# A change to a kernel

A Trainium2 kernel in raw Bass. Each change is traced through the code before it is run; then its result is given, and at the end why.

## The inputs

From the reference program:

~~~python
D_MODEL = 1024
BATCH = 1
SEQ = 1024
DEPTH = 2
DEC_BATCH = 8
DEC_SEQ = 16
PAST_LEN = 2048
CHUNK = 64
N_MIXERS = 2
N_CONV_LAYERS = (DEPTH + 1) // 2
N_HGRN_LAYERS = DEPTH // 2
CONV_K = 31
HG_HEADS = 8
HG_DK = D_MODEL // HG_HEADS
HG_DV = D_MODEL // HG_HEADS
HG_BLOCK = 16
D_FF = 2816
FFN_K = 3
EPS = 1e-6
kernel_name = 'hybrid_conformer_hgrn2_stream_step'
_drawn_inputs = setup_inputs
def setup_inputs(seed: int = 0) -> dict:
    key = jax.random.key(seed)
    ks = iter(jax.random.split(key, 32))
    def nrm(shape, scale):
        return jax.random.normal(next(ks), shape, jnp.float32) * scale
    D, F = D_MODEL, D_FF
    NC, NH = N_CONV_LAYERS, N_HGRN_LAYERS
    return {
        'x_prompt': nrm((BATCH, SEQ, D), 1.0),
        'x_sample': nrm((DEC_BATCH, DEC_SEQ, D), 1.0),
        'cache_conv': nrm((NC, DEC_BATCH, CONV_K - 1, D), 0.5),
        'state_hgrn': nrm((NH, DEC_BATCH, HG_HEADS, HG_DK, HG_DV), 0.5),
        'cache_ffn': nrm((DEPTH, DEC_BATCH, FFN_K - 1, 2 * F), 1.0),
        'norm_mix_w': 1.0 + nrm((DEPTH, D), 0.02),
        'norm_ffn_w': 1.0 + nrm((DEPTH, D), 0.02),
        'norm_final_w': 1.0 + nrm((D,), 0.02),
        'cv_w_pw1': nrm((NC, D, 2 * D), D ** -0.5),
        'cv_b_pw1': nrm((NC, 2 * D), 0.02),
        'cv_w_dw': nrm((NC, CONV_K, D), CONV_K ** -0.5),
        'cv_b_dw': nrm((NC, D), 0.02),
        'cv_ln_g': 1.0 + nrm((NC, D), 0.02),
        'cv_ln_b': nrm((NC, D), 0.02),
        'cv_w_pw2': nrm((NC, D, D), D ** -0.5),
        'cv_b_pw2': nrm((NC, D), 0.02),
        'hg_w_in': nrm((NH, D, 4 * D), D ** -0.5),
        'hg_lb_logits': nrm((NH, D), 0.5),
        'hg_norm_w': 1.0 + nrm((NH, D), 0.02),
        'hg_w_o': nrm((NH, D, D), D ** -0.5),
        'ff_w_up': nrm((DEPTH, D, 2 * F), D ** -0.5),
        'ff_b_up': nrm((DEPTH, 2 * F), 0.02),
        'ff_w_dw': nrm((DEPTH, FFN_K, 2 * F), FFN_K ** -0.5),
        'ff_b_dw': nrm((DEPTH, 2 * F), 0.02),
        'ff_w_down': nrm((DEPTH, F, D), F ** -0.5),
        'ff_b_down': nrm((DEPTH, D), 0.02),
    }
def setup_inputs(seed=0):
    import zlib
    import numpy as np
    out = dict(_drawn_inputs(seed))
    spreads = {}
    factors = {'norm_final_w': 8.2,
     'cv_ln_g': 2.974,
     'cv_ln_b': 3.327,
     'hg_norm_w': 22.359,
     'cv_b_pw2': 2.715,
     'ff_b_dw': 3.55,
     'ff_b_down': 2.781}
    for name, (base, spread) in spreads.items():
        noise = np.random.default_rng([zlib.crc32(name.encode()), seed]).standard_normal(out[name].shape)
        drawn = base * np.exp(spread * noise) if base else spread * noise
        out[name] = __import__('jax').numpy.asarray(drawn.astype(out[name].dtype))
    for name, factor in factors.items():
        out[name] = (out[name] * factor).astype(out[name].dtype)
    return out
~~~

## The kernel

This version passes the check below. Parts that the changes do not touch are left out, as marked.

~~~python
from contextlib import ExitStack
import concourse.bass as bass
from concourse import mybir
ALU = mybir.AluOpType
ACT = mybir.ActivationFunctionType
F32 = mybir.dt.float32
F32R = mybir.dt.float32r
U8 = mybir.dt.uint8
P = 128
D = 1024
SEQ = 1024
NB, NS = 8, 16
T = SEQ + NB * NS
# ... lines 14 to 29 left out
TCH = T // P
PCH = SEQ // P
# ... lines 32 to 87 left out
for _h in range(HEADS):
    SMALLS += [("SUM", _h - 1), ("VT", _h), ("L0", _h)] if _h else [("L0", _h), ("VT", _h)]
    SMALLS += [(f"L{_l}", _h) for _l in range(1, LEVELS)]
    SMALLS += [(_n, _h) for _n in ("KT", "DS", "NS", "O")]
SMALLS += [("SUM", HEADS - 1)]
def up_stored(layer, i, half):
    at = 0 if i == 0 and half == 0 else 6 * (i // 2) + (2 * (i % 2) + 1 if half else 2 if i % 2 else -2)
# ... lines 95 to 102 left out
NARROW = ("SUM", "L5", "L7", "NS")
# ... lines 104 to 112 left out
        self.sem, self.n, self.i, self.per = sem, 0, 0, 0
# ... lines 114 to 119 left out
        self.i, self.per, self.start = i, per, self.n
# ... lines 121 to 124 left out
def build(nc, d_w, d_x, d_par, d_taps, d_ffp, d_fhist, d_chist, d_state, d_const, d_mask,
          o_y, o_convp, o_convs, o_hgp, o_hgs, o_ffn):
    with ExitStack() as ctx:
# ... lines 128 to 147 left out
        def over(name, at, shape, dt=F32):
# ... lines 149 to 162 left out
        GS = over("GS", XH_AT + GS_AT, [P, NB * NS])
        OPS = over("OPS", W_AT, [P, RING, 1024], F32R)
        RAW = [over("RAW0", XH_AT + RAW0_AT, [P, 2, 1024]), over("RAW1", X_AT + 4 * T, [P, 2, 1024])]
        U = over("U", XH_AT + U_AT, [P, 2, 2 + SEQ + NB * (2 + NS)])
        C = over("C", X_AT + KD * T - 2 * (SEQ + NB * (2 + NS)), [P, 2, SEQ + NB * (2 + NS)])
# ... lines 168 to 176 left out
        HGA = sb("HGA", [P, ARENA_F])
        at = [0]
# ... lines 179 to 197 left out
        at[0] = squares_at
        CSQ = cut(3, T, of=HGA)
        CACC = WT_FLAT[:, 2 * BLK * SW:2 * BLK * SW + T]
        at[0] = 4 * T
# ... lines 202 to 206 left out
        EXT = 2 + SEQ + NB * (2 + NS)
        CE = EXT - 2
        at[0] = 3 * T
        DIAG = cut(T)
        at[0] = XB_LOW
# ... lines 212 to 214 left out
        at[0] = 2 * (ARENA_F // 2) - 2 * T
# ... lines 216 to 219 left out
        at[0] = 10 * T
        SQ = cut(2, T)
        ACC = cut(T)
        at[0] = 0
# ... lines 224 to 231 left out
        KT = cut(TCH, P, of=HGA)
# ... lines 233 to 235 left out
        ST = cut(PCH, P, of=HGA)
        VM = cut(NB, P, of=HGA)
# ... lines 238 to 240 left out
        T1, NT2, NT3, B11, B21, B22, T4 = 3, 2, 4, 0, 1, 5, 6
        IN_X = {(T4, 1): 0, (T1, 2): 1, (B22, 2): 2, (NT2, 2): 3}
        XL_AT = KD * T
        IN_XH = {(NT3, 2): (XL_AT, 1), (T4, 2): (XL_AT + T, 2), (B11, 2): (XL_AT + 2 * T, 3),
                 (B21, 2): (XL_AT + 3 * T, 4), (T1, 3): (FREE_AT, 4), (B11, 3): (XL_AT + 4 * T, 5),
                 (B21, 3): (FREE_AT + T, 5), (B22, 3): (XL_AT + 5 * T, 6), (NT2, 3): (FREE_AT + 2 * T, 6),
                 (NT3, 3): (XL_AT + 6 * T, 7), (T4, 3): (XL_AT + 7 * T, KD)}
        BACK_AT = [RAW0_AT] + [IN_XH[sp][0] for sp in ((B11, 2), (B11, 3), (B21, 2), (B21, 3), (NT2, 3), (T1, 3), (NT3, 2))]
# ... lines 249 to 275 left out
        HIGHS = [(s, p) for p in range(2) for s in (B11, B21, NT2, T1, NT3, B22, T4)]
        HIGHS += [(T1, 2), (NT2, 2), (B22, 2), (NT3, 2), (B11, 2), (T4, 2), (B21, 2), (B11, 3)]
        HIGHS += [(B21, 3), (T1, 3), (NT2, 3), (NT3, 3), (T4, 3), (B22, 3)]
        LOWS = [(s, p) for p in range(2) for s in (B11, B21, NT2, T1, NT3, B22, T4)]
        LOWS += [(T1, 2), (NT2, 2), (NT3, 2), (B22, 2), (B11, 2), (T4, 2), (B21, 2), (B11, 3)]
        LOWS += [(B21, 3), (NT2, 3), (T1, 3), (NT3, 3), (B22, 3), (T4, 3)]
# ... lines 282 to 291 left out
        BANKS = ctx.enter_context(nc.psum_tensor("BANKS", [P, 8, 512], F32))
# ... lines 293 to 304 left out
        def small(what):
            p = small_place(what)
            return FLAT[:, SMALL_AT[p]:SMALL_AT[p] + (SEQ if p else T)]
# ... lines 308 to 311 left out
        def chunk(what, c):
            return small(what)[:, c * P:(c + 1) * P]
# ... lines 314 to 391 left out
        def third(k):
            return slice(k * CW, (k + 1) * CW)
# ... lines 394 to 420 left out
        def blocks(eng, c):
            for q in range(4):
                own = slice(q * BLK, (q + 1) * BLK)
# ... lines 424 to 429 left out
        def _(sp):
# ... lines 431 to 438 left out
            def ffn(layer, u0):
# ... lines 440 to 464 left out
                done(B21)
# ... lines 466 to 494 left out
            for m in range(KD):
                u, cols = U_WO + m, slice(m * P, (m + 1) * P)
# ... lines 497 to 508 left out
        def _(pool):
# ... lines 510 to 524 left out
            def square(q0, m, sq=SQ, acc=ACC):
                pool.wait_ge(sq_rdy, q0 + m + 1)
                a = sq[:, m % sq.shape[1], :]
                if m == 0:
                    nc.gpsimd.tensor_copy(acc, a).then_inc(sq_add, 1)
                else:
                    pool.wait_ge(sq_add, q0 + m)
                    nc.gpsimd.tensor_tensor(acc, acc, a, ALU.add).then_inc(sq_add, 1)
# ... lines 533 to 545 left out
            def up_first(i, layer):
                for s, b in ((B11, 0), (B21, 1)):
# ... lines 548 to 567 left out
            def ffn(layer, u0, t0, q0):
                square(q0, KD - 2, SQ_IN, ACC_IN)
                up_first(0, layer)
                up_one(0, layer, t0)
                up_rest(0, layer, lambda: square(q0, KD - 1, SQ_IN, ACC_IN))
# ... lines 573 to 617 left out
            for m in range(KD - 2):
                split(U_PW2 + 2 + m)
                square(Q_F0, m, SQ_IN, ACC_IN)
            ffn(0, U_F0, T_F0, Q_F0)
            split(U_HG)
            for m in range(KD - 3):
                square(Q_HG, m)
            split(U_HG + 1)
            for m in range(KD - 3, KD):
                square(Q_HG, m)
            for u in range(U_HG + 2, U_WO + 2):
                split(u)
            for m in range(KD - 2):
                split(U_WO + 2 + m)
                square(Q_F1, m, SQ_IN, ACC_IN)
            ffn(1, U_F1, T_F1, Q_F1)
            for m in range(KD - 2):
                square(Q_FIN, m)
# ... lines 636 to 642 left out
        def _(pe):
# ... lines 644 to 646 left out
            def product(n, parts, lows=None, hand_over=False, between=None):
                last = len(parts) - 1
                for k, (wh, wl, xh, xl) in enumerate(parts):
# ... lines 650 to 653 left out
                    for q, (w, x) in enumerate(((wh, xh), (wh, xl), (wl, xh))):
                        for c in range(NCH):
                            ins = nc.tensor.matmul(ps_bank(n, c), w, x[:, third(c)],
                                                   start=(k == 0 and q == 0), stop=(k == last and q == 2),
                                                   skip_group_check=between is not None)
# ... lines 659 to 677 left out
            def ffn(layer, t0, u0, m0, q0, last=None):
                def product_part(i, s, pairs):
                    r = PRODUCTS * (layer * FT + i) + s
                    w, out = op(r), region(i, s)
                    for p in pairs:
# ... lines 683 to 685 left out
                        for q, (a, b) in enumerate(((0, 0), (0, 1), (1, 0))):
                            for c in range(2):
                                cols = slice(c * SUB, (c + 1) * SUB)
                                ins = nc.tensor.matmul(out[:, cols], w[:, a, p, :], x[:, b, cols],
                                                       start=s in OPENS and p == 0 and q == 0,
                                                       stop=p == PAIRS - 1 and q == 2, skip_group_check=True)
                    if p == PAIRS - 1:
                        ins.then_inc(up_done, 1)
                def ready(i, s):
# ... lines 695 to 703 left out
                    elif s == B21:
# ... lines 705 to 752 left out
            def convolved(c, g0=0, g1=BLK):
# ... lines 754 to 758 left out
                for g in range(g0, g1):
# ... lines 760 to 763 left out
                    for t in range(2):
                        blocks_of = XT[t][:, g, :].rearrange("p (r b) -> p r b", r=1).broadcast_to([P, times, COLS])
                        ins = nc.tensor.matmul(out, WT[:, g, t, :], blocks_of, start=t == 0, stop=t == 1,
                                               skip_group_check=True)
# ... lines 768 to 775 left out
            def mean(k, c):
# ... lines 777 to 781 left out
                ins = nc.tensor.matmul(ps_bank(T_MEAN, c), NEG_MEAN, (MSUM if k < EARLY else X[:, k, :])[:, third(c)],
                                       start=k < EARLY, stop=k == KD - 1, skip_group_check=True)
# ... lines 784 to 840 left out
            def variance(c):
                if c == 0:
                    free_slot(T_VAR)
                for p in range(KD // 2):
                    pe.wait_ge(pair_rdy, KD // 2 * c + p + 1)
                    for t in range(NCH):
                        ins = nc.tensor.matmul(ps_bank(T_VAR, c)[:, t * P:(t + 1) * P],
                                               LSQ[:, KD * c + 2 * p, t * P:(t + 1) * P], ONES,
                                               start=p == 0 and t == 0, stop=p == KD // 2 - 1 and t == NCH - 1,
                                               skip_group_check=True)
# ... lines 851 to 871 left out
            def ln_row(j, c, k):
# ... lines 873 to 875 left out
                for q, (w, x) in enumerate(((wh, XH), (wh, XL), (wl, XH))):
                    ins = nc.tensor.matmul(ps_bank(T_PW2 + j, c), w, x[:, k, third(c)],
                                           start=(k == 0 and q == 0), stop=(k == KD - 1 and q == 2),
                                           skip_group_check=True)
# ... lines 880 to 883 left out
                        ln_row(j, c, k)
            for j in range(2):
                for k in range(KD):
                    ins = ln_row(j, NCH - 1, k)
                ins.then_inc(ps_full, 1 if j else T_PW2 + 1 - T_MEAN)
            for m in range(2, KD):
                big(T_PW2 + m, U_PW2 + m, hand_over=m == KD - 1)
            ffn(0, T_F0, U_F0, M_F0, Q_F0)
            def part(what, h, k0, k1, lows=None):
                a = big_no(what, h)
                s = (U_HG + a) % 2
                if k0 == 0:
                    pe.wait_ge(w_split, U_HG + a + 1)
                    if (what, h) == ("F", 0):
                        emptied(pe, T_HG - 2)
                    elif (what, h) == ("Q", 0):
                        emptied(pe, T_HG - 1)
                    else:
                        pe.wait_ge(a_free, a)
                for k in range(k0, k1):
                    if lows is not None:
                        pe.wait_ge(x_lo, lows + k + 1)
                    wh, wl = WH[:, s, k * P:(k + 1) * P], WL[:, s, k * P:(k + 1) * P]
                    for q, (w, x) in enumerate(((wh, XH), (wh, XL), (wl, XH))):
                        for c in range(NCH):
                            ins = nc.tensor.matmul(big_place(what, h)[:, c, :], w, x[:, k, third(c)],
                                                   start=(k == 0 and q == 0), stop=(k == KD - 1 and q == 2),
                                                   skip_group_check=True)
                if k1 == KD:
                    ins.then_inc(a_full, 1)
            def first_values():
                a = big_no("V", 0)
                s = (U_HG + a) % 2
                pe.wait_ge(w_split, U_HG + a + 1)
                for c in range(NCH):
                    if c < NCH - 1:
                        pe.wait_ge(bank_read, c + 1)
                    else:
                        emptied_big(pe, "F", 0)
                    for k in range(KD):
                        wh, wl = WH[:, s, k * P:(k + 1) * P], WL[:, s, k * P:(k + 1) * P]
                        for q, (w, x) in enumerate(((wh, XH), (wh, XL), (wl, XH))):
                            ins = nc.tensor.matmul(big_place("V", 0)[:, c, :], w, x[:, k, third(c)],
                                                   start=(k == 0 and q == 0), stop=(k == KD - 1 and q == 2))
                ins.then_inc(a_full, 1)
            def take(what, h):
                n = small_rank(what, h)
                if n:
                    pe.wait_ge(s_free[small_place(what)], n)
                elif small_place(what):
                    pe.wait_ge(mb_free, M_HG + 3)
                else:
                    emptied_big(pe, "Q", 0)
            def scores(l, h):
                if l == 0:
                    emptied_big(pe, "Q", h)
                pe.wait_ge(kq, h * (LEVELS + 1) + l + 1)
                what = f"L{l}"
                take(what, h)
                for c in range(TCH if l < STREAM_LEVELS else PCH):
                    a = slice(c * P, (c + 1) * P)
                    ins = nc.tensor.matmul(chunk(what, c), KRS[h % 2][:, a], QFS[h % 2][:, a], start=True, stop=True)
                ins.then_inc(s_full, 1)
            def values(h):
                emptied_big(pe, "V", h)
                take("VT", h)
                if h:
                    stream_sums()
                for c in range(TCH):
                    ins = nc.tensor.transpose(chunk("VT", c), VF[:, c, :], IDENT)
                ins.then_inc(s_full, 1)
            def stream_sums():
                nc.tensor.matmul(STREAM_SUMS, ONES, OSQ[:, PCH, :], start=True, stop=True)
            def keys(h):
                pe.wait_ge(kq, (h + 1) * (LEVELS + 1))
                take("KT", h)
                for c in range(TCH):
                    ins = nc.tensor.transpose(chunk("KT", c), KRS[h % 2][:, c * P:(c + 1) * P], IDENT)
                ins.then_inc(s_full, 1)
            def stream_states(h):
# ... lines 964 to 972 stand in the diff
                for c in range(PCH):
                    ins = nc.tensor.matmul(chunk("DS", c), KT[:, c, :], VT[:, c, :], start=True, stop=True)
                ins.then_inc(s_full, 1)
            def outputs(h):
                emptied_small(pe, "DS", h)
                pe.wait_ge(state_in, 16 * (h + 1))
                take("O", h)
                q = QFS[h % 2]
                for c in range(TCH):
                    nc.tensor.matmul(chunk("O", c), VT[:, c, :], SC[:, c, :], start=True, stop=c in (0, PCH))
                    if 0 < c < PCH:
                        nc.tensor.matmul(chunk("O", c), ST[:, c - 1, :], q[:, c * P:(c + 1) * P],
                                         start=False, stop=True)
                for b in range(NB):
                    a = PCH * P + b * NS
                    ins = nc.tensor.matmul(chunk("O", PCH)[:, b * NS:(b + 1) * NS], SIN[:, b, :],
                                           q[:, a:a + NS], start=False, stop=True, skip_group_check=True)
                ins.then_inc(s_full, 1)
            def sums(h):
                pe.wait_ge(osq_rdy, h + 1)
                take("SUM", h)
                if h == HEADS - 1:
                    emptied_small(pe, "O", h)
                    stream_sums()
                squares = OSQ.rearrange("p c t -> p (c t)")
                for a in range(0, SEQ, 512):
                    ins = nc.tensor.matmul(small("SUM")[:, a:a + 512], ONES, squares[:, a:a + 512], start=True, stop=True)
                ins.then_inc(s_full, 1)
            part("F", 0, 0, KD, lows=P_HG)
            part("Q", 0, 0, 5)
            stats(M_HG, Q_HG)
            part("Q", 0, 5, KD)
            first_values()
            scores(0, 0)
            part("G", 0, 0, 3)
            values(0)
            part("G", 0, 3, 6)
            scores(1, 0)
            part("G", 0, 6, KD)
            for h in range(HEADS - 2):
                if h:
                    part("G", h, 0, 2)
                    sums(h - 1)
                    part("G", h, 2, 3)
                    values(h)
                    part("G", h, 3, 4)
                    scores(0, h)
                    part("G", h, 4, 6)
                    scores(1, h)
                    part("G", h, 6, KD)
                scores(2, h)
                part("V", h + 1, 0, 3)
                scores(3, h)
                part("V", h + 1, 3, 6)
                scores(4, h)
                part("V", h + 1, 6, KD)
                scores(5, h)
                part("F", h + 1, 0, 3)
                scores(6, h)
                part("F", h + 1, 3, KD)
                scores(7, h)
                part("Q", h + 1, 0, 2)
                keys(h)
                part("Q", h + 1, 2, 4)
                state_steps(h)
                stream_states(h)
                part("Q", h + 1, 4, KD)
                outputs(h)
            h = HEADS - 2
            part("V", h + 1, 0, 2)
            sums(h - 1)
            part("V", h + 1, 2, 3)
            values(h)
            part("V", h + 1, 3, 4)
            scores(0, h)
            part("V", h + 1, 4, 6)
            scores(1, h)
            part("V", h + 1, 6, KD)
            scores(2, h)
            part("F", h + 1, 0, 3)
# ... lines 1053 to 1093 left out
            def projected(m, k0, k1):
# ... lines 1095 to 1105 left out
                for k in range(k0, k1):
# ... lines 1107 to 1109 left out
                    for q, (w, x) in enumerate(((wh, XH), (wh, XL), (wl, XH))):
                        for c in range(NCH):
                            ins = nc.tensor.matmul(ps_bank(T_HG + m, c), w, x[:, k, third(c)],
                                                   start=(k == 0 and q == 0), stop=(k == KD - 1 and q == 2),
                                                   skip_group_check=True)
# ... lines 1115 to 1136 left out
            def fin_sum(c):
# ... lines 1138 to 1140 left out
                for squares in (ACC, SQ[:, 1, :]):
                    if squares is not ACC:
                        pe.wait_ge(last_sq, c + 1)
                    for t in range(NCH):
                        a = c * CW + t * P
                        ins = nc.tensor.matmul(MB[:, c % 2, t * P:(t + 1) * P], squares[:, a:a + P], ONES,
                                               start=squares is ACC and t == 0,
                                               stop=squares is not ACC and t == NCH - 1, skip_group_check=True)
# ... lines 1149 to 1171 left out
        def _(act):
# ... lines 1173 to 1211 left out
            def history_out(c):
                act.wait_ge(glu_done, c + 1)
                act.dma_start(o_convs[c], streams(c)[:, :, NS:NS + HIST]).then_inc(cache_out[c % 3], 16)
# ... lines 1215 to 1238 left out
            def new_streams(c):
                act.wait_ge(stmp_rdy, TOEPLITZ.index(c) + 1)
                A(X[:, c, SEQ:T].rearrange("p (b s) -> p b s", b=NB), STMP[:, :, 0:NS], ACT.Copy).then_inc(str_rdy, 1)
# ... lines 1242 to 1305 left out
                return lambda m: emptied(act, t - KD + m)
            def ffn(layer, t0, m0, q0, gain, late):
                def keep(m):
                    act.dma_start(XKEPT[m], X[:, m, :]).then_inc(res_kept[m // 2], 16)
                def square(m):
                    if m:
                        act.wait_ge(sq_add, q0 + m)
                    A(SQ_IN[:, 0, :], X[:, m, :], ACT.Square).then_inc(sq_rdy, 1)
                def freed(s, p):
                    if (s, p) == (B22, 2):
                        act.wait_ge(xb_lo, low_no(layer, T4, 1))
                        act.wait_ge(res_kept[1], 32 * (layer + 1))
                    elif (s, p) in IN_XH:
                        k = IN_XH[s, p][1]
                        full(act, t0 - 1) if k == KD else act.wait_ge(x_used, late + k)
                def scaled(p):
                    freed(B22, p)
                    A(whole(B22, p), half(2 * p + 1, 1), ACT.Identity, scale=PAR[:, gain, 2 * p + 1:2 * p + 2]
                      ).then_inc(xb_y, 1)
                def high(s, p):
                    freed(s, p)
                    out, g = xb(s, p)[:, 0, :], PAR[:, gain, 2 * p:2 * p + 1]
                    if s == B11:
                        ins = A(out, half(2 * p, 0), ACT.Identity, scale=g)
                    elif s == B21:
                        ins = A(out, half(2 * p + 1, 0), ACT.Identity, scale=PAR[:, gain, 2 * p + 1:2 * p + 2])
                    elif s == B22:
                        act.wait_ge(xb_y, layer * PAIRS + p + 1)
                        ins = A(out, whole(s, p), ACT.Identity)
                    else:
                        act.wait_ge(xb_sum, sum_no(layer, s, p))
                        ins = A(out, whole(s, p), ACT.Identity, scale=g) if s == T1 else A(out, whole(s, p), ACT.Identity)
                    ins.then_inc(xb_hi, 1)
                def cast(i, s):
                    gi = layer * FT + i
                    r = PRODUCTS * gi + s
                    if i == 0 and s < RING:
                        act.wait_ge(w_split, U_F1 if layer else U_F0)
                        if s in (0, 5):
                            full(act, t0 - 2)
                        elif s in (2, 3):
                            full(act, t0 - 1)
                    else:
                        act.wait_ge(up_done, r - RING + 1)
                    if s in (B11, B21, T4):
                        act.wait_ge(up_raw[i % 2], 32 * (gi // 2 + 1))
                        source = raw(i, 1, 1) if s == T4 else raw(i, 0, s)
                    else:
                        n, t = {NT2: (2, 1), T1: (1, 0), NT3: (4, 1), B22: (3, 0)}[s]
                        act.wait_ge(op_sum, 4 * gi + n)
                        source = tmp(t)
                    A(op(r)[:, 0], source, ACT.Copy).then_inc(op_hi, 1)
                xf = x_final(t0)
                xf(0)
                act.dma_start(FFP, d_ffp[layer]).then_inc(fpar_in, 16)
                for p in range(2):
                    if p:
                        xf(2)
                    keep(2 * p)
                    square(2 * p)
                    high(B11, p)
                    xf(2 * p + 1)
                    keep(2 * p + 1)
                    square(2 * p + 1)
                    high(B21, p)
                    scaled(p)
                    for s in (NT2, T1, NT3, B22, T4):
                        high(s, p)
                for m in (4, 5):
                    xf(m)
                    keep(m)
                    square(m)
                scaled(2)
                for s in (T1, NT2, B22):
                    high(s, 2)
                xf(6)
                keep(6)
                square(6)
                for s in (NT3, B11, T4, B21):
                    high(s, 2)
# ... lines 1386 to 1397 stand in the diff
                A(RSTD[:, 0:1], EPSC, ACT.Sqrt)
                act.wait_ge(sq_add, q0 + KD)
                act.dma_start(FHIST, d_fhist[layer]).then_inc(hist_ld, 16)
                def roots():
                    for n, c in enumerate(SUM_ORDER):
                        act.wait_ge(mb_full, m0 + n + 1)
                        A(RSTD[:, third(c)], sums_of(c), ACT.Sqrt, bias=EPSC, scale=1.0 / D).then_inc(mb_free, 1)
                def streams(half):
                    return U[:, half, 2 + SEQ:].rearrange("p (b s) -> p b s", b=NB)[:, :, 2:]
                def first_half(i, s, half):
                    A(U[:, half, 2:2 + HALF], region(i, s), ACT.Copy).then_inc(read_a, 1)
                def second_half(i, s, half):
                    A(U[:, half, 2 + HALF:2 + SEQ], region(i, s)[:, 0:SEQ - HALF], ACT.Copy)
                    A(streams(half), region(i, s)[:, SEQ - HALF:].rearrange("p (b s) -> p b s", b=NB), ACT.Copy
                      ).then_inc(read_a, 1)
                def tap(i, half):
                    gi, at = layer * FT + i, 2 * i + half
                    if half:
                        act.wait_ge(read_v, 4 * gi + 4)
                    else:
                        act.wait_ge(a_rdy, gi + 1)
                    if gi:
                        act.wait_ge(g_rdy, gi)
                        if half == 0:
                            act.wait_ge(g_kept, 32 * gi)
                    A(C[:, half, :], U[:, half, 2:EXT], ACT.Identity, bias=CB[:, at:at + 1],
                      scale=FFP[:, at, FW2:FW2 + 1]).then_inc(tap_done, 1)
                    bias = FFP[:, at, FBU:FBU + 1]
                    A(UOUT[:, at, 0:2], U[:, half, SEQ:SEQ + 2], ACT.Identity, bias=bias)
                    ac.inc(A(UOUT[:, at, 2:].rearrange("p (b s) -> p b s", b=NB),
                             U[:, half, 2 + SEQ:].rearrange("p (b s) -> p b s", b=NB)[:, :, NS:NS + 2],
                             ACT.Identity, bias=bias))
                def silu(i):
                    act.wait_ge(ca_done, layer * FT + i + 1)
                    A(C[:, 0, :], C[:, 0, :], ACT.Silu).then_inc(silu_done, 1)
                def spill(i):
                    act.wait_ge(g_rdy, layer * FT + i + 1)
                    act.dma_start(GKEPT[layer, i, :, 0:SEQ], C[:, 0, 0:SEQ]).then_inc(g_kept, 16)
                    act.dma_start(GKEPT[layer, i, :, SEQ:T], GS[:]).then_inc(g_kept, 16)
                def done(i, s):
                    act.wait_ge(up_done, PRODUCTS * (layer * FT + i) + s + 1)
                def load_gates(j):
                    act.dma_start(GR[:], GKEPT[layer, 2 * j:2 * j + 2].rearrange("g p t -> p g t")).then_inc(g_in, 16)
                def gates_high(j):
                    n = layer * FGROUPS + j
                    act.wait_ge(g_in, 16 * (n + 1))
                    if j < 2:
                        done(FT - 1, B21 if j == 0 else NT3)
                    else:
                        full(act, t0 + KD * (j - 1) - 1)
                    A(GHL[j % 2][:, 0], GR[:], ACT.Copy).then_inc(g_hi, 1)
                for i in range(FT):
                    gi = layer * FT + i
                    if i == 1:
                        act.wait_ge(tab_rdy, layer + 1)
                        act.wait_ge(xb_lo, low_no(layer, *LAST_LOW))
                        act.wait_ge(res_kept[2], 32 * (layer + 1))
                        act.wait_ge(res_kept[3], 32 * (layer + 1))
                    if i:
                        tap(i - 1, 0)
                        tap(i - 1, 1)
                    done(i, B11)
                    if gi:
                        act.wait_ge(ca_done, gi)
                    first_half(i, B11, 0)
                    if i == 0:
                        for s in (4, 5):
                            cast(0, s)
                    cast(i, 6)
                    if i:
                        silu(i - 1)
                    if i < FT - 1:
                        cast(i + 1, 0)
                    else:
                        load_gates(0)
                    done(i, NT2)
                    second_half(i, NT2, 0)
                    if i == 0:
                        roots()
                    if i < FT - 1:
# ... lines 1478 to 1509 left out
            act.dma_start(VM, d_mask).then_inc(mask_in, 16)
# ... lines 1511 to 1518 left out
            def tokens(what, h, dst):
                full_small(act, what, h)
                ins = A(flat(dst), small(what), ACT.Copy)
# ... lines 1522 to 1524 left out
            def stream_root():
                return A(OSQ[:, PCH, :], STREAM_SUMS, ACT.Sqrt, bias=EPSC, scale=1.0 / P)
            def root(h):
# ... lines 1528 to 1530 left out
                A(flat(OSQ)[:, 0:SEQ], small("SUM"), ACT.Sqrt, bias=EPSC, scale=1.0 / P
# ... lines 1532 to 1535 left out
            def states_out(h):
                emptied_small(act, "DS", h)
                act.dma_start(o_hgp[h], ST[:, PCH - 1, :]).then_inc(state_out, 16)
                emptied_small(act, "NS", h)
                act.dma_start(o_hgs[h], VM).then_inc(state_out, 16)
            def output_of(h):
                full_small(act, "O", h)
                act.wait_ge(norm_rdy, h)
                A(flat(OSQ), small("O"), ACT.Square).then_inc(osq_rdy, 1)
                if h == 0:
                    act.wait_ge(kept, 16 * KD)
                A(X[:, h, :], small("O"), ACT.Copy).then_inc(s_free[small_place("O")], 1)
# ... lines 1548 to 1555 left out
            for h in range(HEADS):
# ... lines 1557 to 1565 left out
                tokens("KT", h, KT)
# ... lines 1567 to 1614 left out
        def _(dve):
# ... lines 1616 to 1621 left out
            for b in range(3):
                V.memset(GLUS[b][:, 0:HIST], 0.0)
                V.memset(GLUS[b][:, SEQ + HIST:PW], 0.0)
                dc.inc(V.memset(GLUS[b][:, PW:].rearrange("p (b s) -> p b s", b=NB)[:, :, HIST + NS:SW], 0.0))
# ... lines 1626 to 1638 left out
            def scaled(n, dst, free=True):
                ins = V.tensor_tensor(pieces(dst), ps(n), pieces(RSTD[:]), ALU.mult)
                return ins.then_inc(ps_free[n % 2], 1) if free else ins
# ... lines 1642 to 1669 left out
            def gate_in(c):
                n = pw1_tile("G", c)
                full(dve, n)
                scaled(n, X[:, c, :])
            def glu_of(c):
                xc, x_str, glu, g_str = glu_parts(c)
                g_new, s_new, n = glu[:, HIST:HIST + SEQ], g_str[:, :, HIST:HIST + NS], pw1_tile("V", c)
# ... lines 1677 to 1689 left out
            def taps(c, k0, k1):
# ... lines 1691 to 1694 left out
                for k in range(k0, k1):
                    w = TAPS[:, k, c:c + 1]
                    last = k == CONV_K - 1
                    for dst, sums, src in ((xc[:, 0:SEQ] if last else SUMS, SUMS, glu[:, k:k + SEQ]),
                                           (x_str, x_str, g_str[:, :, k:k + NS])):
# ... lines 1700 to 1827 left out
            def operands(layer, t0, gain, late, finish):
# ... lines 1829 to 1854 left out
                def lower(s, p):
                    dve.wait_ge(xb_hi, high_no(layer, s, p))
                    out, high = xb(s, p)[:, 1, :], xb(s, p)[:, 0, :].bitcast(F32)
                    if s in (B11, B21, T1):
                        m = 2 * p + (s == B21)
                        source = whole(T1, p) if s == T1 else half(m, 0)
                        ins = V.scalar_tensor_tensor(out=out, in0=source, scalar=g(m), in1=high,
                                                     op0=ALU.mult, op1=ALU.subtract)
                    else:
                        ins = V.tensor_tensor(out, whole(s, p), high, ALU.subtract)
# ... lines 1865 to 1877 left out
                for p in range(2):
# ... lines 1879 to 1882 left out
                    lower(B21, p)
# ... lines 1884 to 1900 left out
                for s in (T4, B21):
# ... lines 1902 to 1905 left out
                lower(B21, 3)
# ... lines 1907 to 1914 left out
            def ffn(layer, t0, m0, bias, hand_over):
# ... lines 1916 to 1941 left out
                def a_first(i):
                    done(i, B21)
                    dve.wait_ge(read_a, 3 * (layer * FT + i) + 1)
                    V.tensor_tensor(prompt(0, 0, HALF), region(i, B21), prompt(0, 0, HALF), ALU.add).then_inc(read_v, 1)
# ... lines 1946 to 2062 left out
            def pick(l, h):
                what = f"L{l}"
                n = TCH if l < STREAM_LEVELS else PCH
                if l:
                    emptied_small(dve, f"L{l - 1}", h)
                V.copy_predicated(SC[:, 0:n, :], MASK[:, l:l + 1, :].broadcast_to([P, n, P]),
                                  small(what)[:, 0:n * P].rearrange("p (c t) -> p c t", c=n)
# ... lines 2070 to 2106 left out
            def stream_values(h):
# ... lines 2108 to 2110 left out
                V.tensor_tensor(VM, VT[:, PCH:PCH + 1, :].broadcast_to([P, NB, P]),
                                ROWM.rearrange("p (b a) -> p b a", a=1).broadcast_to([P, NB, P]), ALU.mult
                                ).then_inc(vm_rdy, 1)
            def states(h):
                full_small(dve, "DS", h)
                a, w = tot[LEVELS - 1]
                for c in range(PCH):
# ... lines 2118 to 2124 left out
                    if c < PCH - 1:
                        dc.inc(ins)
                ins.then_inc(s_free[small_place("DS")], 1)
            def stream_states(h):
                full_small(dve, "NS", h)
# ... lines 2130 to 2132 left out
                dc.inc(V.tensor_tensor(VM, SIN, decay.broadcast_to([P, NB, P]), ALU.mult))
                mine()
                vm = VM.rearrange("p b v -> p (b v)")
                V.tensor_tensor(vm, vm, small("NS"), ALU.add).then_inc(s_free[small_place("NS")], 1)
# ... lines 2137 to 2141 left out
            dc.inc(V.tensor_copy(MASK, VM))
# ... lines 2143 to 2254 left out
def kernel(x_prompt, x_sample, cache_conv, state_hgrn, cache_ffn,
# ... lines 2256 to 2289 left out
    of = [dict(zip("QFVG", (w_in[k * HEADS + h] for k in range(4))),
               W=w_o[:, :, h, :].transpose(1, 0, 2).reshape(P, 1024)) for h in range(HEADS)]
# ... lines 2292 to 2298 left out
    x = np.concatenate([arr(x_prompt)[0], arr(x_sample).reshape(NB * NS, D)])
# ... lines 2300 to 2312 left out
    const = np.concatenate([(s == t), np.ones((P, P), bool), (s // NS == np.arange(NB)[None, :])], 1)
# ... lines 2314 to 2320 left out
    ins = {"w": np.stack(stream), "x": x, "par": par, "taps": taps, "ffp": ffp, "fhist": fhist, "chist": chist,
           "state": state, "const": const.astype(np.float32), "mask": mask.astype(np.float32)}
# ... lines 2323 to 2339 left out
    return (y[:SEQ][None], y[SEQ:].reshape(NB, NS, D), convp, hgp, f[:, None, 0:2], convs, hgs,
            f[:, 2:].reshape(2, NB, 2, 2 * FF))
~~~

## The check

Each version is built for the chip and then run in the instruction-level simulator with its race detector on. The run must end, and the outputs must be finite and agree with the reference within bounds. A version can fail by a data race, a semaphore race, a deadlock, NaN or inf, wrong values, a read of memory that it has not written, or a refusal by the build. The simulator fills memory that was never written with NaN and refuses most reads of bytes that still belong to an earlier tile.

## Change 1, to the kernel above

~~~diff
--- before.py
+++ after.py
@@ -964,9 +964,10 @@
                 emptied_small(pe, "KT", h)
                 pe.wait_ge(vm_rdy, h + 1)
                 take("NS", h)
-                for b in range(0, NB, 4):
-                    ins = nc.tensor.matmul(small("NS")[:, b * P:(b + 4) * P], KT[:, PCH, :], VM[:, b:b + 4, :],
-                                           start=True, stop=True)
+                for b in (0, 4, 2, 6):
+                    rows = slice(b * NS, (b + 2) * NS)
+                    ins = nc.tensor.matmul(small("NS")[:, b * P:(b + 2) * P], KT[rows, PCH, :], VM[rows, b:b + 2, :],
+                                           start=True, stop=True, skip_group_check=True)
                 ins.then_inc(s_full, 1)
             def state_steps(h):
                 take("DS", h)
@@ -1386,12 +1387,12 @@
                 high(B11, 3)
                 cast(0, 0)
                 cast(0, 1)
+                xf(7)
+                scaled(3)
+                high(B21, 3)
+                square(7)
                 cast(0, 2)
                 cast(0, 3)
-                xf(7)
-                square(7)
-                scaled(3)
-                high(B21, 3)
                 for s in (T1, NT2, NT3, T4, B22):
                     high(s, 3)
                 keep(7)
~~~

### Trace

1. The hunks.
- Hunk 1, PE `stream_states`: two matmuls over 128 rows become four, `b` in (0, 4, 2, 6), each over 32 partitions `rows` of `KT` and `VM`, writing 256 columns of `small("NS")` in PSUM, with `skip_group_check=True`. `s_full` is still incremented by the last matmul.
- Hunk 2, ACT `ffn`: `xf(7)`, `scaled(3)`, `high(B21, 3)`, `square(7)` move ahead of `cast(0, 2)`, `cast(0, 3)`, and `square(7)` now follows the two others. It touches `X[:, 7, :]`, `SQ_IN`, `whole(B22, 3)`, `xb(B21, 3)`, `xb_y`, `xb_hi`, `sq_rdy`, `sq_add`, `op_hi`, `op_sum`.

2. Hunk 1 by hand, with `NS = 16`, `P = 128`, fp32 columns of 4 bytes.
- b=0: rows 0:32, columns 0:256, bytes 0 to 1023.
- b=4: rows 64:96, columns 512:768, bytes 2048 to 3071.
- b=2: rows 32:64, columns 256:512, bytes 1024 to 2047.
- b=6: rows 96:128, columns 768:1024, bytes 3072 to 4095.
The four pieces cover all 1024 columns that `V.tensor_tensor(vm, vm, small("NS"), ALU.add)` reads. Both operands start at 0, 64, 32, 96, matching each other; these are the tile positions that the Trainium skill, "TensorE: Matmul & The Clock Gate", allows. A builder limit on partition 96 is not stated there.

3. Are the values kept? `VM` is `VT[:, PCH]` times `ROWM`, and the host constant is `s // NS == np.arange(NB)`, so stream b is nonzero only on rows 16b to 16b+15. For b=2 the streams 2 and 3 live on rows 32:64, exactly `rows`; for b=6 streams 6 and 7 live on 96:128. The dropped rows added zeros. Each matmul has `start=True`, which clears written-bits but not data, and nothing accumulates, so the earlier piece in the bank survives. The arithmetic is unchanged.

4. Do two of the new matmuls share a bank? The old code wrote columns 0:512 and 512:1024 with one matmul each, and one matmul output fits one 2 KiB bank, so `small("NS")` is bank aligned: first bank A is columns 0:512, second bank B is 512:1024. The new order of writes is A (b=0), B (b=4), A (b=2), B (b=6). The stationary operand has 128 columns, so every output covers all 128 partitions, hence all four quadrants.

5. Are the writers of one bank ordered? Bank A is written by row tile 0 (b=0) and row tile 32 (b=2); bank B by row tile 64 and row tile 96. The Trainium skill, "PSUM — Partial Sum Buffer", states that different row tiles may not access one bank at the same time, that software must synchronise them, and that such a pair in one bank and quadrant raises a collision error. Matmuls start and end in program order, but distinct row tiles run together, starting about 4 ns apart, while each streams 256 columns. So b=2 starts while b=0 is still writing; the single matmul to bank B between them is itself on another row tile and does not hold b=2 back. Inside the loop there is no `wait_ge` and no `then_inc`; `ins.then_inc(s_full, 1)` sits on b=6 only. `skip_group_check=True` adds no ordering. This is an unordered same-bank pair, first at h=0 after `state_steps(0)`, and again for every head up to 7.

6. Hunk 2, counts. The order of `xb_hi` increments stays `(B11, 3)`, `(B21, 3)`, `(T1, 3)`, as in `HIGHS`. `op_hi` still counts casts 0, 1, 2, 3; `xb_y` reaches `layer * PAIRS + 4` at `scaled(3)`; `sq_rdy` still counts m = 6 then 7. No wait value shifts.

7. Hunk 2, reads and overwrites. `xf(7)` still precedes all readers of `X[:, 7, :]`. `scaled(3)` keeps `freed(B22, 3)`, which waits `x_used >= late + 6`; `high(B21, 3)` keeps `x_used >= late + 5`. Was the dropped `full(act, t0 - 1)` of `cast(0, 2)` guarding these writes? Only `(T4, 3)` has `k == KD`, and it waits for that itself and stays after the casts. `square(7)` keeps `sq_add >= q0 + 7`, which protects `SQ_IN[:, 0, :]`.

8. Hunk 2, a cycle? `square(7)` needs Pool's `square(q0, KD - 2)`, the first call of Pool's `ffn`, which needs only `sq_rdy` from `square(6)`, issued earlier. `xf(7)` now blocks ACT before casts 2 and 3; it depends on PE tile `t0 - 1`, which `cast(0, 2)` already awaited through `full(act, t0 - 1)`. The bodies of `x_final`, `up_one` and the DVE `operands` order are left out, so a dependence on casts 2 and 3 cannot be read there; the printed lines show none.

9. Weighing. Hunk 2 closes on every printed wait, and a hang there would come first, in layer 0's `ffn`, but nothing printed points to one. Hunk 1 is numerically right, yet step 5 finds row tiles 0 and 32 writing bank A, and 64 and 96 writing bank B, with no semaphore between them, on every head. A refusal of the partition-96 operand ranks below, lacking a stated rule. The forecast is a PSUM bank conflict in `stream_states(0)`.

Verdict before the run: it fails with a data race (chance of passing: 27 in 100).

### Result

The version failed with a data race.

~~~text
PsumBankConflict: PSUM bank conflict (core 0): PE WRITE(BANKS) and the earlier PE WRITE(BANKS) both use PSUM bank 6, partitions 0-31, and nothing orders them: the earlier instruction is PE instruction #7983 and engine PE is only synchronized with PE instructions through #7956. PSUM collision: two Tensor Engine matmuls from different row tiles (stationary operands at SBUF partitions 0 and 32, tiling mode 32x128) write the same PSUM bank quadrant (partitions 0-127 and 0-127) without ordering. The PE array runs different row tiles of one tiling mode concurrently; on trn2 this is NRT error 1004 (PSUM_COLLISION) at 4 or more fp32 columns per matmul and silently wrong sums at 1-2 columns.
Prior Instruction I-11153 :  PE Matmult wait:S[s_free1]>=2 out=[dt.float32@BANKS_set+3072:[[4096, 128], [1, 256]]] in=[dt.float32@HGA_set+15872:[[17664, 32], [1, 256]], dt.float32@HGA_set+11392:[[17664, 32], [1, 128]]] start_tensor_calc=True stop_tensor_calc=True tile_size=(32, 128) tile_position=(0, 0) 
Current Instruction I-11155 :  PE Matmult out=[dt.float32@BANKS_set+3328:[[4096, 128], [1, 256]]] in=[dt.float32@HGA_set+581376:[[17664, 32], [1, 256]], dt.float32@HGA_set+576640:[[17664, 32], [1, 128]]] start_tensor_calc=True stop_tensor_calc=True tile_size=(32, 128) tile_position=(32, 0) 
~~~

## Trying a fix

Step 5 found it: bank A is bank 6, I-11153 is b=0 (row tile 0, column 3072) and I-11155 is b=2 (row tile 32, column 3328). Each bank needs one row tile; 64-row tiles give that without a semaphore, and no other printed place splits rows.

~~~diff
--- before.py
+++ after.py
@@ -965,8 +965,8 @@
                 pe.wait_ge(vm_rdy, h + 1)
                 take("NS", h)
-                for b in (0, 4, 2, 6):
-                    rows = slice(b * NS, (b + 2) * NS)
-                    ins = nc.tensor.matmul(small("NS")[:, b * P:(b + 2) * P], KT[rows, PCH, :], VM[rows, b:b + 2, :],
-                                           start=True, stop=True, skip_group_check=True)
+                for b in range(0, NB, 4):
+                    rows = slice(b * NS, (b + 4) * NS)
+                    ins = nc.tensor.matmul(small("NS")[:, b * P:(b + 4) * P], KT[rows, PCH, :], VM[rows, b:b + 4, :],
+                                           start=True, stop=True)
                 ins.then_inc(s_full, 1)
             def state_steps(h):
~~~

Rows 0:64 now write only bank 6 and rows 64:128 only bank 7, so the two row tiles share no bank. Streams b to b+3 live on exactly those 64 rows, so only zeros are dropped, and the last matmul still raises s_full. The remaining risk is hunk 2 in layer 1, or a later fault that the stop at head 0 hid; layer 0 ran past hunk 2, which makes that less likely. Chance of passing: 88 in 100.

The patched version passed the check.

The run confirms that the conflict is gone and that hunk 2 passes beside the repair; the patched version was not run on a chip, and neither hunk was tested alone. The patch cures the fault without added waits. It gives up the 32-row split: two row tiles instead of four. The forecast's "only bank 6" and "only bank 7" are read from one message; the call `small("NS")` names no head, so the other heads write the same two banks.

## Why change 1 failed

The rule stands in the message and in the Trainium skill, "PSUM — Partial Sum Buffer": different row tiles of one tiling mode may not write one bank quadrant at the same time unless software orders them. Before the change, all 128 rows and one matmul per bank protected these lines. A chip would be harmed: 256 columns exceed the 4 at which trn2 raises error 1004 (not run on a chip).

The trace in hindsight. Step 5 decided it, on the bank layout of step 4. Step 8 is wrong in one detail, which does not touch the cause. Pool's `square(q0, KD - 2)` waits not only on `sq_rdy` but also on `sq_add >= q0 + 6`, which Pool's own earlier squares raise. The line printed just above ACT's `ffn`, `return lambda m: emptied(act, t - KD + m)`, which appears to end `x_final`, would make `xf(7)` wait for tile `t0 - 1` to be emptied, by its name a later event than the `full(act, t0 - 1)` that `cast(0, 2)` awaits; step 8 is right about the tile but leaves this out. Step 8 left a doubt over left-out lines (`x_final`, `up_one`, DVE `operands`); the patched version keeps hunk 2 and passed, which settles that doubt in the simulator. The failing version was built and ran, so the partition-96 operand doubted in steps 2 and 9 was not refused by the build. The second pair, tiles 64 and 96 in the next bank, is not named by the message; it likely conflicts too (not run), and the patched version no longer has it.

To carry over. When a matmul is split into partition slices of its operands, list the row tile, PSUM bank and quadrants of each piece. Pieces from different row tiles of one tiling mode that write the same bank quadrant must be moved to different bank quadrants, put on one row tile, or ordered by a wait or an explicit drain, since interleaving them in program order does not separate them.
